# Finer memory key/value fills spread through the head loop, an earlier start on the output square sums, and narrower waits before the query and router products

A Trainium2 kernel in raw Bass, reviewed for correctness before it was run.

## The reference

~~~python
import jax, jax.numpy as jnp
from jax import lax
import numpy as np
D_MODEL = 1024
BATCH = 1
SEQ = 256
DEPTH = 1
CHUNK = 64
Q_BLOCK = 128
RMS_EPS = 1e-6
FOX_HEADS = 8
FOX_HEAD_DIM = 64
FOX_WIDTH = FOX_HEADS * FOX_HEAD_DIM
MLA_HEADS = 8
MLA_Q_LORA = 384
MLA_KV_LORA = 256
MLA_NOPE_DIM = 64
MLA_ROPE_DIM = 32
MLA_V_DIM = 64
MLA_WIDTH = MLA_HEADS * MLA_V_DIM
ROPE_BASE = 10000.0
MIX_WIDTH = FOX_WIDTH + MLA_WIDTH
IN_SIZES = (FOX_WIDTH, FOX_WIDTH, FOX_WIDTH, FOX_HEADS, MLA_Q_LORA, MLA_KV_LORA, MLA_ROPE_DIM)
IN_COLS = sum(IN_SIZES)
MEM_TOKENS = 256
MEM_HEADS = 4
MEM_HEAD_DIM = 128
MEM_WIDTH = MEM_HEADS * MEM_HEAD_DIM
N_EXPERTS = 32
TOP_K = 4
D_EXPERT = D_MODEL
SWIGLU_LIMIT = 7.0
SWIGLU_ALPHA = 1.702
kernel_name = 'hybrid_fox_mla_moe_stream_encoder'
def rmsnorm(x, g):
    xf = x.astype(jnp.float32)
    y = xf * lax.rsqrt(jnp.mean(xf * xf, axis=-1, keepdims=True) + RMS_EPS)
    return (y * g.astype(jnp.float32)).astype(x.dtype)
def rope_tables(seq_len):
    inv = 1.0 / (ROPE_BASE ** (jnp.arange(0, MLA_ROPE_DIM, 2, dtype=jnp.float32) / MLA_ROPE_DIM))
    ang = jnp.arange(seq_len, dtype=jnp.float32)[:, None] * inv[None, :]
    return jnp.cos(ang), jnp.sin(ang)
def apply_rope(x, cos, sin):
    half = x.shape[-1] // 2
    x1, x2 = x[..., :half], x[..., half:]
    cos = cos.astype(x.dtype)
    sin = sin.astype(x.dtype)
    return jnp.concatenate([x1 * cos - x2 * sin, x2 * cos + x1 * sin], axis=-1)
def to_heads(y, n_heads):
    b, s, _ = y.shape
    return y.reshape(b, s, n_heads, -1).transpose(0, 2, 1, 3)
def from_heads(y):
    b, h, s, d = y.shape
    return y.transpose(0, 2, 1, 3).reshape(b, s, h * d)
def frame_causal(t, s):
    return s <= t
def chunk_causal(t, s):
    return (s // CHUNK) <= (t // CHUNK)
def blocked_attention(q, k, v, mask_fn, decay=None):
    b, h, s_len, dk = q.shape
    dv = v.shape[-1]
    nb = s_len // Q_BLOCK
    scale = dk ** -0.5
    kpos = jnp.arange(s_len, dtype=jnp.int32)
    qb = q.reshape(b, h, nb, Q_BLOCK, dk).transpose(2, 0, 1, 3, 4)
    starts = jnp.arange(nb, dtype=jnp.int32) * Q_BLOCK
    if decay is None:
        xs = (qb, starts)
    else:
        xs = (qb, starts, decay.reshape(b, h, nb, Q_BLOCK).transpose(2, 0, 1, 3))
    def block(args):
        qi, start = args[0], args[1]
        tpos = start + jnp.arange(Q_BLOCK, dtype=jnp.int32)
        logits = jnp.einsum('bhqd,bhkd->bhqk', qi, k).astype(jnp.float32) * scale
        if decay is not None:
            logits = logits + (args[2][..., :, None] - decay[..., None, :])
        allowed = mask_fn(tpos[:, None], kpos[None, :])
        logits = jnp.where(allowed, logits, -jnp.inf)
        p = jax.nn.softmax(logits, axis=-1).astype(v.dtype)
        return jnp.einsum('bhqk,bhkd->bhqd', p, v)
    out = lax.map(block, xs)
    return out.transpose(1, 2, 0, 3, 4).reshape(b, h, s_len, dv)
def parallel_mixer(a, w_in, b_f, g_q_lat, w_uq, g_kv_lat, w_ukv, g_fox_out, g_mla_out, w_o, cos, sin):
    b, s_len, _ = a.shape
    points = np.cumsum(IN_SIZES)[:-1].tolist()
    proj = a @ w_in
    fq, fk, fv, f_logit, q_lat, kv_lat, k_rope = jnp.split(proj, points, axis=-1)
    log_f = jax.nn.log_sigmoid(f_logit.astype(jnp.float32) + b_f.astype(jnp.float32))
    decay = jnp.cumsum(log_f, axis=1).transpose(0, 2, 1)
    o_fox = blocked_attention(to_heads(fq, FOX_HEADS), to_heads(fk, FOX_HEADS),
                              to_heads(fv, FOX_HEADS), frame_causal, decay)
    o_fox = from_heads(o_fox)
    q = (rmsnorm(q_lat, g_q_lat) @ w_uq).reshape(b, s_len, MLA_HEADS, MLA_NOPE_DIM + MLA_ROPE_DIM)
    q_nope, q_pe = q[..., :MLA_NOPE_DIM], q[..., MLA_NOPE_DIM:]
    q_pe = apply_rope(q_pe, cos[:, None, :], sin[:, None, :])
    kv = (rmsnorm(kv_lat, g_kv_lat) @ w_ukv).reshape(b, s_len, MLA_HEADS, MLA_NOPE_DIM + MLA_V_DIM)
    k_nope, v = kv[..., :MLA_NOPE_DIM], kv[..., MLA_NOPE_DIM:]
    k_pe = apply_rope(k_rope, cos, sin)[:, :, None, :]
    k_pe = jnp.broadcast_to(k_pe, (b, s_len, MLA_HEADS, MLA_ROPE_DIM))
    q_full = jnp.concatenate([q_nope, q_pe], axis=-1).transpose(0, 2, 1, 3)
    k_full = jnp.concatenate([k_nope, k_pe], axis=-1).transpose(0, 2, 1, 3)
    o_mla = from_heads(blocked_attention(q_full, k_full, v.transpose(0, 2, 1, 3), chunk_causal))
    mixed = jnp.concatenate([rmsnorm(o_fox, g_fox_out), rmsnorm(o_mla, g_mla_out)], axis=-1)
    return mixed @ w_o
def memory_cross_attention(a, mem_n, w_q, w_kv, w_o):
    q = to_heads(a @ w_q, MEM_HEADS)
    kv = mem_n @ w_kv
    k = to_heads(kv[..., :MEM_WIDTH], MEM_HEADS)
    v = to_heads(kv[..., MEM_WIDTH:], MEM_HEADS)
    logits = jnp.einsum('bhqd,bhmd->bhqm', q, k).astype(jnp.float32) * (MEM_HEAD_DIM ** -0.5)
    p = jax.nn.softmax(logits, axis=-1).astype(v.dtype)
    o = jnp.einsum('bhqm,bhmd->bhqd', p, v)
    return from_heads(o) @ w_o
def moe_ffn(a, w_router, b_router, w_gate_up, b_gate_up, w_down, b_down):
    b, s_len, d = a.shape
    t = a.reshape(-1, d)
    logits = (t @ w_router + b_router).astype(jnp.float32)
    top_v, top_i = lax.top_k(logits, TOP_K)
    top_w = jax.nn.softmax(top_v, axis=-1)
    gates = jnp.sum(jax.nn.one_hot(top_i, N_EXPERTS, dtype=jnp.float32) * top_w[..., None], axis=1)
    gates = gates.astype(t.dtype)
    y = jnp.zeros_like(t)
    for e in range(N_EXPERTS):
        gu = t @ w_gate_up[e] + b_gate_up[e]
        gate = jnp.minimum(gu[:, :D_EXPERT], SWIGLU_LIMIT)
        up = jnp.clip(gu[:, D_EXPERT:], -SWIGLU_LIMIT, SWIGLU_LIMIT)
        act = gate * jax.nn.sigmoid(SWIGLU_ALPHA * gate) * (up + 1.0)
        y = y + gates[:, e:e + 1] * (act @ w_down[e] + b_down[e])
    return y.reshape(b, s_len, d)
def setup_inputs(seed: int = 0) -> dict:
    key = jax.random.key(seed)
    ks = jax.random.split(key, 26)
    L = DEPTH
    def normal(k, shape, scale):
        return jax.random.normal(k, shape, jnp.float32) * scale
    def gain(k, shape):
        return 1.0 + 0.02 * jax.random.normal(k, shape, jnp.float32)
    return {
        'x': normal(ks[0], (BATCH, SEQ, D_MODEL), 1.0),
        'mem': normal(ks[1], (BATCH, MEM_TOKENS, D_MODEL), 1.0),
        'g_mix': gain(ks[2], (L, D_MODEL)),
        'w_in': normal(ks[3], (L, D_MODEL, IN_COLS), D_MODEL ** -0.5),
        'b_f': jax.random.uniform(ks[4], (L, FOX_HEADS), jnp.float32, 1.0, 4.0),
        'g_q_lat': gain(ks[5], (L, MLA_Q_LORA)),
        'w_uq': normal(ks[6], (L, MLA_Q_LORA, MLA_HEADS * (MLA_NOPE_DIM + MLA_ROPE_DIM)), MLA_Q_LORA ** -0.5),
        'g_kv_lat': gain(ks[7], (L, MLA_KV_LORA)),
        'w_ukv': normal(ks[8], (L, MLA_KV_LORA, MLA_HEADS * (MLA_NOPE_DIM + MLA_V_DIM)), MLA_KV_LORA ** -0.5),
        'g_fox_out': gain(ks[9], (L, FOX_WIDTH)),
        'g_mla_out': gain(ks[10], (L, MLA_WIDTH)),
        'w_o': normal(ks[11], (L, MIX_WIDTH, D_MODEL), MIX_WIDTH ** -0.5),
        'g_mem_q': gain(ks[12], (L, D_MODEL)),
        'w_mem_q': normal(ks[13], (L, D_MODEL, MEM_WIDTH), D_MODEL ** -0.5),
        'g_mem_kv': gain(ks[14], (L, D_MODEL)),
        'w_mem_kv': normal(ks[15], (L, D_MODEL, 2 * MEM_WIDTH), D_MODEL ** -0.5),
        'w_mem_o': normal(ks[16], (L, MEM_WIDTH, D_MODEL), MEM_WIDTH ** -0.5),
        'g_ffn': gain(ks[17], (L, D_MODEL)),
        'w_router': normal(ks[18], (L, D_MODEL, N_EXPERTS), D_MODEL ** -0.5),
        'b_router': normal(ks[19], (L, N_EXPERTS), 0.01),
        'w_gate_up': normal(ks[20], (L, N_EXPERTS, D_MODEL, 2 * D_EXPERT), D_MODEL ** -0.5),
        'b_gate_up': normal(ks[21], (L, N_EXPERTS, 2 * D_EXPERT), 0.02),
        'w_down': normal(ks[22], (L, N_EXPERTS, D_EXPERT, D_MODEL), D_EXPERT ** -0.5),
        'b_down': normal(ks[23], (L, N_EXPERTS, D_MODEL), 0.02),
        'g_final': gain(ks[24], (D_MODEL,)),
    }
def reference(x, mem, g_mix, w_in, b_f, g_q_lat, w_uq, g_kv_lat, w_ukv, g_fox_out, g_mla_out, w_o,
              g_mem_q, w_mem_q, g_mem_kv, w_mem_kv, w_mem_o, g_ffn, w_router, b_router,
              w_gate_up, b_gate_up, w_down, b_down, g_final):
    cos, sin = rope_tables(x.shape[1])
    h = x
    for l in range(DEPTH):
        h = h + parallel_mixer(rmsnorm(h, g_mix[l]), w_in[l], b_f[l], g_q_lat[l], w_uq[l],
                               g_kv_lat[l], w_ukv[l], g_fox_out[l], g_mla_out[l], w_o[l], cos, sin)
        h = h + memory_cross_attention(rmsnorm(h, g_mem_q[l]), rmsnorm(mem, g_mem_kv[l]),
                                       w_mem_q[l], w_mem_kv[l], w_mem_o[l])
        h = h + moe_ffn(rmsnorm(h, g_ffn[l]), w_router[l], b_router[l], w_gate_up[l],
                        b_gate_up[l], w_down[l], b_down[l])
    return rmsnorm(h, g_final)
_drawn_inputs = setup_inputs
def setup_inputs(seed=0):
    import zlib
    import numpy as np
    out = dict(_drawn_inputs(seed))
    spreads = {}
    factors = {'g_mem_q': 6.537,
     'g_mem_kv': 4.009,
     'b_gate_up': 18.581,
     'b_down': 21.229,
     'g_final': 8.163,
     'g_ffn': 4.355,
     'b_router': 6.22}
    for name, (base, spread) in spreads.items():
        noise = np.random.default_rng([zlib.crc32(name.encode()), seed]).standard_normal(out[name].shape)
        drawn = base * np.exp(spread * noise) if base else spread * noise
        out[name] = __import__('jax').numpy.asarray(drawn.astype(out[name].dtype))
    for name, factor in factors.items():
        out[name] = (out[name] * factor).astype(out[name].dtype)
    return out
~~~

## The kernel before

This version passed the check below.

Parts that the change does not touch are left out, as marked.

~~~python
from contextlib import ExitStack
import numpy as np
import concourse.bass as bass
from concourse import mybir
F32 = mybir.dt.float32
I32 = mybir.dt.int32
ALU = mybir.AluOpType
ACT = mybir.ActivationFunctionType
AX = mybir.AxisListType.X
P = 128
D = 1024
S = 256
TT = S // P
DC = D // P
EPS = 1e-6
HEADS = 8
DH = 64
ROPE = 32
HALF = ROPE // 2
DQ = DH + ROPE
QL, KL = 384, 256
REST = HEADS + QL + KL + ROPE
MEM_HEADS = 4
MD = 128
E = 32
TOPK = 4
SEATS = 64
AHEAD = 4
LIMIT, ALPHA = 7.0, 1.702
MASKED = -1e30
C_ID, C_TRI, C_FOX, C_MLA, C_SEAT, C_COS, C_SIN = 0, 128, 640, 1024, 1408, 1536, 1568
C_AUG, C_DEL, C_ONE, C_LIM, C_END = 1600, 1604, 1608, 1609, 1612
GAINS = (("g_mix", 8), ("g_q_lat", 3), ("g_kv_lat", 2), ("g_fox_out", 4), ("g_mla_out", 4),
         ("g_mem_q", 8), ("g_mem_kv", 8), ("g_ffn", 8))
G_AT = {}
for _n, _c in GAINS:
    G_AT[_n] = sum(c for _, c in GAINS[:len(G_AT)])
G_ALL = sum(c for _, c in GAINS)
def constants():
# ... lines 40 to 43 left out
    c[:, C_TRI:C_TRI + 2 * S] = tri.reshape(TT, P, S).transpose(1, 0, 2).reshape(P, TT * S)
    for at, ok in ((C_FOX, tok[None, :] <= tok[:, None]), (C_MLA, tok[None, :] // 64 <= tok[:, None] // 64)):
        m = np.where(ok, 0.0, MASKED).astype(np.float32)
        c[:, at:at + P] = m[:P, :P]
        c[:, at + P:at + P + S] = m[P:, :]
    c[:, C_SEAT:C_SEAT + P] = np.tile(np.arange(SEATS), P // SEATS)
    inv = (1.0 / (np.float32(10000.0) ** (np.arange(0, ROPE, 2, dtype=np.float32) / ROPE))).astype(np.float32)
    ang = tok.astype(np.float32)[:, None] * inv[None, :]
    for at, f in ((C_COS, np.cos), (C_SIN, np.sin)):
        c[:, at:at + TT * HALF] = f(ang).astype(np.float32).reshape(TT, P, HALF).transpose(1, 0, 2).reshape(P, -1)
    for base in (0, 64):
        lo, hi = slice(base, base + 8), slice(base + 32, base + 40)
        c[hi, C_AUG] = 8.0
        c[lo, C_AUG + 1] = -8.0
        c[lo, C_AUG + 2] = 1.0
        c[hi, C_AUG + 3] = 1.0
        for pair in range(HEADS // 2):
            h = 2 * pair + base // 64
            c[base + h, C_DEL + pair] = c[base + 32 + h, C_DEL + pair] = 1.0
    c[:, C_ONE] = 1.0
    c[:, C_LIM:C_LIM + 3] = (SEATS, 2 * SEATS, 3 * SEATS)
    return c
def fills():
    order = [("gT", 0)]
    def stage(name, n):
        order.extend((name, i) for i in range(n))
    stage("xT", 4)
    stage("rest", 4)
    stage("v", 2)
    stage("qk", 4)
    stage("latT", 3)
    stage("decay", 1)
    stage("uq", 4)
    stage("ukv", 4)
    stage("mqT", 4)
    stage("mkT", 4)
    stage("memT", 4)
    for i in range(2 * HEADS + 3):
        if i < 2 * HEADS:
            order.append(("S", i))
        if 2 <= i < 2 * HEADS + 2:
            order.append(("T", i - 2))
        if i >= 3:
            order.append(("PV", i - 3))
        if i in (2, 5, 8, 11):
            order.append(("memkv", (i - 2) // 3))
    stage("oss", 1)
    stage("wo", 8)
    stage("h1T", 4)
    stage("mq", 2)
    for i in range(MEM_HEADS + 3):
        if i < MEM_HEADS:
            order.append(("cS", i))
        if 2 <= i < MEM_HEADS + 2:
            order.append(("cT", i - 2))
        if i >= 3:
            order.append(("cPV", i - 3))
    stage("mo", 4)
    stage("h2T", 4)
    stage("router", 1)
    stage("rank", 1)
    return order
ORDER = fills()
FILL = {key: n for n, key in enumerate(ORDER)}
BANKS = 8
Y0 = len(ORDER)
Y_BANK = [(Y0 + i) % BANKS for i in range(4)]
X_BANK, A_BANK, B_BANK, D_BANK = [(Y0 + 4 + i) % BANKS for i in range(4)]
GATHER_BANK = (X_BANK, B_BANK)
def layer_kernel(nc, A, out):
    with ExitStack() as ctx:
        def sb(name, width, dt=F32):
            return ctx.enter_context(nc.sbuf_tensor(name, [P, width], dt))
        def sem(name):
            return ctx.enter_context(nc.semaphore(name))
        bank = [ctx.enter_context(nc.psum_tensor(f"bank{i}", [P, 512], F32)) for i in range(BANKS)]
        SLOT = 4096
# ... lines 121 to 141 left out
        nit = sb("nit", 1, I32)
        def v3(t, a, at=0, n=None, rows=slice(None)):
            n = n or t.shape[1] - at
            return t[rows, at:at + n].rearrange("p (a b) -> p a b", a=a)
# ... lines 146 to 170 left out
        fz = slots[:, 5 * SLOT + 3328:5 * SLOT + 3328 + 64].rearrange("p (k t h) -> p k t h", k=4, t=TT)
        def slot(c, a, n, at=0):
            return slots[:, c * SLOT + at:c * SLOT + at + n].rearrange("p (a b) -> p a b", a=a)
        w_qk = slot(0, DC, DC * 1024)
# ... lines 175 to 258 left out
        def wait_drained(eng, name, i=0):
            n = FILL[(name, i)]
            eng.wait_ge(drained[n % BANKS], n // BANKS + 1)
        def fill_sem(name, i=0):
            return filled[FILL[(name, i)] % BANKS]
        def drain_sem(name, i=0):
            return drained[FILL[(name, i)] % BANKS]
        def dram(name, pat, **kw):
# ... lines 267 to 269 left out
        def _(sp):
            def load(name, dst, src):
                sp.dma_start(dst, src).then_inc(loaded[name], 16)
            w_in = dram("w_in", "o (c p) n -> p (o c) n", p=P)
            load("x", h_v, dram("x", "b (t p) d -> p (b t) d", p=P))
            at = 0
            for name, n in GAINS:
                load("gains", graw[at:at + n, :], dram(name, "o (c q) -> (o c) q", q=P))
                at += n
            load("cst", cst[:, :], A["constants"])
            load("w_rest", w_rest, w_in[:, :, 1536:1536 + REST])
# ... lines 281 to 286 left out
            load("mem", mem_v, dram("mem", "b (t p) d -> p (b t) d", p=P))
            load("w_r", v3(wr, DC), dram("w_router", "o (c p) n -> p (o c) n", p=P))
            wait_filled(sp, "qk", 3)
            load("w_mkv", w_mkv, dram("w_mem_kv", "o (c p) n -> p (o c) n", p=P))
            load("w_mq", w_mq, dram("w_mem_q", "o (c p) n -> p (o c) n", p=P))
            wait_filled(sp, "uq", 3)
            load("w_o", w_o, dram("w_o", "o (c p) n -> p (o c) n", p=P))
            wait_filled(sp, "S", HEADS - 1)
            load("w_mo", w_mo, dram("w_mem_o", "o (c p) n -> p (o c) n", p=P))
            w_gu = dram("w_gate_up", "o e (c p) n -> p (o e) c n", p=P)
            w_dn = dram("w_down", "o e (c p) n -> p (o e) c n", p=P)
            def load_rows(dst, src, arrived):
                sp.dma_start(dst, src.rearrange("p o c n -> p (o c) n")).then_inc(arrived, 16)
            def rows(k):
                return slice(4 * k, 4 * k + 4)
            def load_gate(k, p, e):
                load_rows(w_gate[p][k], w_gu[:, bass.ds(e, 1), rows(k), 0:D], gate_loaded[p][k])
            def load_up(k, p, e):
                load_rows(w_up[p][k], w_gu[:, bass.ds(e, 1), rows(k), D:2 * D], (up_loaded[p], up1_loaded)[k])
            def load_down(k, e):
                load_rows(w_down[k], w_dn[:, bass.ds(e, 1), rows(k), :], down_loaded[k])
            wait_filled(sp, "memkv", 3)
            load_gate(0, 0, 0)
            load_gate(1, 0, 0)
            wait_filled(sp, "wo", 7)
            load("b_gu", bgu, dram("b_gate_up", "o e (q n) -> (o e q) n", q=4))
            load_up(1, 0, 0)
            load_down(0, 0)
            wait_filled(sp, "mq", 1)
            load_up(0, 0, 0)
            wait_filled(sp, "cPV", MEM_HEADS - 1)
            load("b_down", bdown, dram("b_down", "o e n -> (o e) n"))
            wait_filled(sp, "mo", 3)
            load_down(1, 0)
            load_gate(0, 1, 1)
            load_gate(1, 1, 1)
            wait_filled(sp, "router", 0)
            load_up(0, 1, 1)
            sp.wait_ge(rounds_ready, 1)
            more_pairs = sp.value_load(nit[0:1, 0:1], min_val=E // 2 - 1, max_val=S // SEATS * E // 2 - 1)
            def refill(used, count, load_piece, *where):
                sp.wait_ge(used, count)
                sp.nop(nofuse=True)
                load_piece(*where)
            def single_pieces(g, p, e):
# ... lines 332 to 334 left out
            def double_pieces(g, p, e):
                refill(gate_used, g + 1, load_gate, 0, p, e)
                refill(gate_full, g + 1, load_gate, 1, p, e)
                refill(up_used, g + 1, load_up, 0, p, e)
            with sp.Fori(0, AHEAD) as pair:
                for p in range(2):
                    g = 2 * pair + p
# ... lines 342 to 350 left out
            for t in range(TT):
                sp.wait_ge(out_ready, t + 1)
                sp.dma_start(out.rearrange("b (t p) d -> p (b t) d", p=P)[:, t, :], xn_v[:, t, :]).then_inc(stored, 16)
            sp.wait_ge(stored, 16 * TT)
        @block.tensor
        def _(pe):
            def transposes(name, i, blocks):
                b = wait_bank(pe, name, i)
                for col, rows, src in blocks:
                    last = nc.tensor.transpose(b[0:rows, col:col + src.shape[0]], src, ident[0:src.shape[0], 0:src.shape[0]])
                last.then_inc(fill_sem(name, i), 1)
            def rows_to_T(name, src):
                for i in range(4):
                    transposes(name, i, [(256 * c + 128 * t, P, src[:, t, (2 * i + c) * P:(2 * i + c + 1) * P])
                                         for c in range(2) for t in range(TT)])
            def product(name, i, parts, b=None):
                for o, l, r, first, stop in parts:
                    mm = nc.tensor.matmul(o, l, r, start=first, stop=stop)
                mm.then_inc(fill_sem(name, i), 1)
            def contract(o, ls, rs):
                n = len(ls)
                return [(o, ls[k], rs[k], k == 0, k == n - 1) for k in range(n)]
            pe.wait_ge(loaded["cst"], 16)
            pe.wait_ge(loaded["gains"], 16 * len(GAINS))
            transposes("gT", 0, [(0, P, graw[0:G_ALL, :])])
            pe.wait_ge(normed["x"], TT)
# ... lines 377 to 430 left out
            def scores(i):
                b = wait_bank(pe, "S", i)
                parts = []
                for o, q0, n in ((0, 0, P), (P, P, S)):
                    if i < HEADS:
                        r = slice(64 * (i % 2), 64 * (i % 2) + 64)
                        a = slice(64 * (i % 2), 64 * (i % 2) + 40)
                        ls = [qfT[r, i // 2, q0:q0 + P], augL[a, i // 2, q0:q0 + P]]
                        rs = [kfT[r, i // 2, 0:n], aug_right[a, 0:n]]
                    else:
                        ls, rs = [qmT[:, i - HEADS, q0:q0 + P]], [kmT[:, i - HEADS, 0:n]]
                    parts += contract(b[:, o:o + n], ls, rs)
                product("S", i, parts)
            def head_out(i):
                wait_drained(pe, "T", i)
                b = wait_bank(pe, "PV", i)
                v = vf_v if i < HEADS else vm_v
                h, r = i % HEADS, slice(64 * (i % 2), 64 * (i % 2) + 64)
                product("PV", i, [(b[r, 0:S], v[:, 0, h * DH:(h + 1) * DH], probT[:, i % 2, 0:S], True, False),
                                  (b[r, P:S], v[:, 1, h * DH:(h + 1) * DH], probT[:, i % 2, S:S + P], False, True)])
            for i in range(4):
                wait_drained(pe, "qk", i)
            for t in range(TT):
                wait_drained(pe, "v", t)
            pe.wait_ge(aug_ready, 2)
            for i in range(2 * HEADS + 3):
                if i < 2 * HEADS:
                    if i == HEADS:
                        for j in range(4):
                            wait_drained(pe, "mqT", j)
                            wait_drained(pe, "mkT", j)
                            wait_drained(pe, "ukv", j)
                    scores(i)
                if 2 <= i < 2 * HEADS + 2:
                    j = i - 2
                    pe.wait_ge(prob_ready, j + 1)
                    transposes("T", j, [(P * k, P, logit[:, j % 3, P * k:P * (k + 1)]) for k in range(3)])
                if i >= 3:
                    head_out(i - 3)
                if i in (2, 5, 8, 11):
                    n = (i - 2) // 3
                    if n == 0:
                        pe.wait_ge(loaded["w_mkv"], 16)
                        for j in range(4):
                            wait_drained(pe, "memT", j)
                    b = wait_bank(pe, "memkv", n)
                    parts = []
                    if n < 2:
                        for j in range(2):
                            f = 2 * n + j
                            parts += contract(b[:, j * S:(j + 1) * S], [w_mkv[:, c, f * P:(f + 1) * P] for c in range(DC)],
                                              [aT_v[:, c, :] for c in range(DC)])
                    else:
                        t = n - 2
                        parts = contract(b[:, :], [aT_v[:, c, t * P:(t + 1) * P] for c in range(DC)],
                                         [w_mkv[:, c, 512:1024] for c in range(DC)])
                    product("memkv", n, parts)
            for i in range(2 * HEADS):
                wait_drained(pe, "PV", i)
            b = wait_bank(pe, "oss")
            parts = []
            for grp in range(2):
                for t in range(TT):
                    parts += contract(b[:, 2 * grp + t:2 * grp + t + 1],
                                      [sq_v[:, 4 * grp + c, t * P:(t + 1) * P] for c in range(4)], [one] * 4)
            product("oss", 0, parts)
            pe.wait_ge(loaded["w_o"], 16)
            for t in range(TT):
                for grp in range(2):
                    for n in range(2):
                        i = 4 * t + 2 * grp + n
                        b = wait_bank(pe, "wo", i)
                        product("wo", i, contract(b[:, :], [oT_v[:, 4 * grp + c, t * P:(t + 1) * P] for c in range(4)],
                                                  [w_o[:, 4 * grp + c, n * 512:(n + 1) * 512] for c in range(4)]))
            for i in (2, 3, 6, 7):
                wait_drained(pe, "wo", i)
            rows_to_T("h1T", h_v)
            for i in range(4):
                wait_drained(pe, "h1T", i)
            pe.wait_ge(loaded["w_mq"], 16)
            for i in range(2):
                b = wait_bank(pe, "mq", i)
                parts = []
                for j in range(2):
                    f = 2 * i + j
                    parts += contract(b[:, j * S:(j + 1) * S], [w_mq[:, c, f * P:(f + 1) * P] for c in range(DC)],
                                      [aT_v[:, c, :] for c in range(DC)])
                product("mq", i, parts)
            for i in range(2):
                wait_drained(pe, "mq", i)
            for i in range(4):
                wait_drained(pe, "memkv", i)
            for i in range(MEM_HEADS + 3):
                if i < MEM_HEADS:
                    b = wait_bank(pe, "cS", i)
                    product("cS", i, [(b[:, t * S:(t + 1) * S], mq[:, i, t * P:(t + 1) * P], mk[:, i, :], True, True)
                                      for t in range(TT)])
                if 2 <= i < MEM_HEADS + 2:
                    j = i - 2
                    pe.wait_ge(cprob_ready, j + 1)
                    transposes("cT", j, [(k * S + t * P, P, logit[:, j % 3, t * S + k * P:t * S + (k + 1) * P])
                                         for k in range(TT) for t in range(TT)])
                if i >= 3:
                    j = i - 3
                    wait_drained(pe, "cT", j)
                    b = wait_bank(pe, "cPV", j)
                    product("cPV", j, contract(b[:, 0:S], [mv[:, k, j * MD:(j + 1) * MD] for k in range(TT)],
                                               [probT[:, j % 2, k * S:(k + 1) * S] for k in range(TT)]))
            for i in range(MEM_HEADS):
                wait_drained(pe, "cPV", i)
            pe.wait_ge(loaded["w_mo"], 16)
            for t in range(TT):
                for n in range(2):
                    b = wait_bank(pe, "mo", 2 * t + n)
                    product("mo", 2 * t + n, contract(b[:, :], [moT[:, c, t * P:(t + 1) * P] for c in range(MEM_HEADS)],
                                                      [w_mo[:, c, n * 512:(n + 1) * 512] for c in range(MEM_HEADS)]))
            for i in range(4):
                wait_drained(pe, "mo", i)
            rows_to_T("h2T", h_v)
            for i in range(4):
                wait_drained(pe, "h2T", i)
            pe.wait_ge(loaded["w_r"], 16)
            b = wait_bank(pe, "router")
            parts = []
            for t in range(TT):
                parts += contract(b[:, t * E:(t + 1) * E], [aT_v[:, c, t * P:(t + 1) * P] for c in range(DC)],
                                  [wr[:, c * E:(c + 1) * E] for c in range(DC)])
            product("router", 0, parts)
            pe.wait_ge(sel_ready, 1)
            b = wait_bank(pe, "rank")
            product("rank", 0, contract(b[:, 0:E], [tri[:, 0, 0:P]], [sel[:, 0, :]])
                    + contract(b[:, E:2 * E], [tri[:, t, P:S] for t in range(TT)], [sel[:, t, :] for t in range(TT)])
                    + contract(b[0:1, 2 * E:3 * E], [one] * TT, [sel[:, t, :] for t in range(TT)]))
            wait_drained(pe, "rank")
            for i in range(BANKS - 1):
                n = Y0 + i
                pe.wait_ge(drained[n % BANKS], n // BANKS)
            def gather(k):
                for c in range(4):
                    for t in range(TT):
                        mm = nc.tensor.matmul(bank[GATHER_BANK[k]][:, c * P:(c + 1) * P],
                                              xn_v[:, t, (4 * k + c) * P:(4 * k + c + 1) * P],
                                              oh[:, t, :], start=(t == 0), stop=(t == TT - 1))
                mm.then_inc(gathered, 1)
            pe.wait_ge(seats_ready, 1)
            pe.wait_ge(normed["h2"], TT)
# ... lines 577 to 579 left out
            for t in range(TT):
                mm = nc.tensor.transpose(bank[D_BANK][0:E, t * P:(t + 1) * P], gates[:, t, :], ident)
            mm.then_inc(gatesT_full, 1)
            pe.wait_ge(gatesT_ready, 1)
            pe.wait_ge(loaded["b_down"], 16)
            for i in range(4):
                t, n = i // 2, i % 2
                nc.tensor.matmul(bank[Y_BANK[i]][:, :], gatesT[:, t * P:(t + 1) * P], bdown[0:E, n * 512:(n + 1) * 512],
                                 start=True, stop=False, skip_group_check=True)
            def half_rows(b, lhsT, w, arrived, count, used, full, first=True):
                for c in range(DC):
                    if c % (DC // 2) == 0:
# ... lines 592 to 595 left out
                    if c == DC // 2 - 1:
                        mm.then_inc(used, 1)
                mm.then_inc(full, 1)
            def gate_or_up(u, p, b, w, arrived, count, used, full):
                for n in range(2):
# ... lines 601 to 613 left out
            with pe.Fori(0, n_pairs) as pair:
                for p in range(2):
# ... lines 616 to 626 left out
                    for t in range(TT):
                        mm = nc.tensor.transpose(bank_d[:, t * P:(t + 1) * P], ohg[:, p, t, :], ident)
                    mm.then_inc(back_full, 1)
                    if p == 0:
                        scatter(1, 0)
# ... lines 632 to 635 left out
                    for j in range(4):
                        mm = nc.tensor.transpose(bank_a[:, j * P:(j + 1) * P], act_rows[:, j * P:(j + 1) * P], ident)
                    mm.then_inc(actT_full, 1)
                    if p == 0:
                        scatter(1, 1)
# ... lines 641 to 650 left out
        def _(dve):
            V = nc.vector
# ... lines 653 to 666 left out
            def scaled_T(name, gain, i):
                b = wait_filled(dve, name, i)
                for j in range(2):
                    c = 2 * i + j
                    last = V.tensor_scalar(aT_v[:, c, :], b[:, j * S:(j + 1) * S], gT[:, gain + c:gain + c + 1], None, ALU.mult)
                last.then_inc(drain_sem(name, i), 1)
            normalise("x", h_v, xn_v)
            b = wait_filled(dve, "gT")
            V.tensor_copy(gT[:, :], b[:, 0:G_ALL]).then_inc(drain_sem("gT"), 1)
            wait_drained(dve, "gT")
            scaled_T("xT", G_AT["g_mix"], 0)
            scaled_T("xT", G_AT["g_mix"], 2)
            for t in range(TT):
                b = wait_filled(dve, "rest", 2 * t)
                V.tensor_copy(lat[:, t, 0:340], b[:, 0:340]).then_inc(drain_sem("rest", 2 * t), 1)
            dve.wait_ge(loaded["b_f"], 16)
            for t in range(TT):
# ... lines 684 to 706 left out
            for t in range(TT):
                b = wait_filled(dve, "v", t)
                V.tensor_copy(vf_v[:, t, :], b[:, :]).then_inc(drain_sem("v", t), 1)
            for i in range(2):
                b = wait_filled(dve, "qk", i)
                V.tensor_copy(qkf[:, i * 512:(i + 1) * 512], b[:, :]).then_inc(drain_sem("qk", i), 1)
            normalise("mem", mem_v, mem_v)
            for i in range(3):
                b = wait_filled(dve, "latT", i)
                for j in range(2 if i < 2 else 1):
                    c = 2 * i + j
                    g = G_AT["g_q_lat"] + c
                    last = V.tensor_scalar(latT[:, c, :], b[:, j * S:(j + 1) * S], gT[:, g:g + 1], None, ALU.mult)
                last.then_inc(drain_sem("latT", i), 1)
            b = wait_filled(dve, "decay")
            link(V.tensor_scalar(aug_base, b[:, 0:S], cst[:, C_AUG:C_AUG + 1], cst[:, C_AUG + 1:C_AUG + 2], ALU.mult, ALU.add))
            V.tensor_scalar(aug_right, b[:, 0:S], cst[:, C_AUG + 2:C_AUG + 3], cst[:, C_AUG + 3:C_AUG + 4], ALU.mult,
                            ALU.add).then_inc(drain_sem("decay"), 1)
            wait_drained(dve, "decay")
            dve.sem_inc(aug_ready, 1)
# ... lines 727 to 743 left out
            for t in range(TT):
                for n in range(2):
# ... lines 746 to 748 left out
                    V.tensor_copy(vm_v[:, t, 256 * n:256 * (n + 1)].rearrange("p (h d) -> p h d", h=4),
                                  bv[:, :, DH:]).then_inc(drain_sem("ukv", 2 * t + n), 1)
            for i in range(4):
                wait_drained(dve, "uq", i)
# ... lines 753 to 763 left out
            for i in range(4):
                b = wait_filled(dve, "mkT", i)
                V.tensor_copy(kmT[:, 2 * i:2 * i + 2, :], b[0:DQ, :].rearrange("p (h s) -> p h s", h=2)).then_inc(drain_sem("mkT", i), 1)
            wait_filled(dve, "qk", 3)
            for i in (0, 2):
                scaled_T("memT", G_AT["g_mem_kv"], i)
            def head_max(i):
                b = wait_filled(dve, "S", i)
                if i >= 3:
                    wait_filled(dve, "T", i - 3)
                l = logit[:, i % 3, :]
                mask = C_FOX if i < HEADS else C_MLA
                V.scalar_tensor_tensor(out=l[:, 0:384], in0=b[:, 0:384], scalar=(DH if i < HEADS else DQ) ** -0.5,
                                       in1=cst[:, mask:mask + 384], op0=ALU.mult, op1=ALU.add).then_inc(drain_sem("S", i), 1)
                wait_drained(dve, "S", i)
                V.reduce_max(mx[:, i % 3, 0:1], l[:, 0:P], AX)
                link(V.reduce_max(mx[:, i % 3, 1:2], l[:, P:384], AX))
                V.tensor_scalar(nmx[:, i % 3, :], mx[:, i % 3, :], -1.0, None, ALU.mult).then_inc(max_ready, 1)
            def head_probs(i):
                dve.wait_ge(exp_ready, i + 1)
                l = logit[:, i % 3, :]
                link(V.reciprocal(rden[:, i % 3, :], den[:, i % 3, :]))
                V.tensor_scalar(l[:, 0:P], l[:, 0:P], rden[:, i % 3, 0:1], None, ALU.mult)
                V.tensor_scalar(l[:, P:384], l[:, P:384], rden[:, i % 3, 1:2], None, ALU.mult).then_inc(prob_ready, 1)
            for i in range(4):
                wait_filled(dve, "mqT", i)
            for i in range(2 * HEADS + 1):
                if i < 2 * HEADS:
                    head_max(i)
                if i >= 1:
                    head_probs(i - 1)
                if i in (3, 6, 9, 12):
                    n = (i - 3) // 3
                    b = wait_filled(dve, "memkv", n)
                    V.tensor_copy(qkt[:, n * 512:(n + 1) * 512], b[:, :]).then_inc(drain_sem("memkv", n), 1)
            b = wait_filled(dve, "oss")
            V.tensor_scalar(o_ssq, b[:, 0:4], 1.0 / 512, EPS, ALU.mult, ALU.add).then_inc(drain_sem("oss"), 1)
            wait_drained(dve, "oss")
            dve.sem_inc(meansq["o"], 1)
            dve.wait_ge(rooted["o"], 1)
            link(V.reciprocal(o_rstd, o_ssq))
            for t in range(TT):
                for grp in range(2):
                    for n in range(2):
                        i = 4 * t + 2 * grp + n
                        b = wait_filled(dve, "wo", i)
                        if grp == 1:
                            wait_drained(dve, "wo", i - 2)
                        hs = h_v[:, t, n * 512:(n + 1) * 512]
                        V.scalar_tensor_tensor(out=hs, in0=b[:, :], scalar=o_rstd[:, 2 * grp + t:2 * grp + t + 1], in1=hs,
                                               op0=ALU.mult, op1=ALU.add).then_inc(drain_sem("wo", i), 1)
            for i in (0, 2):
                scaled_T("h1T", G_AT["g_mem_q"], i)
            dve.wait_ge(sumsq["h1"], TT)
            inverse_rms("h1", ssq, D, rms, rstd)
            V.tensor_scalar(q_scale, rstd, MD ** -0.5, None, ALU.mult).then_inc(inv_root["h1"], 1)
            link(V.tensor_scalar(q_neg, rstd, -(MD ** -0.5), None, ALU.mult))
            b = wait_filled(dve, "mq", 0)
            V.tensor_copy(latr[:, 0:512], b[:, :]).then_inc(drain_sem("mq", 0), 1)
            for i in range(MEM_HEADS + 1):
                if i < MEM_HEADS:
                    b = wait_filled(dve, "cS", i)
                    link(V.tensor_reduce(mx[:, i % 3, :], b[:, :].rearrange("p (t s) -> p t s", t=TT), AX, ALU.max))
# ... lines 827 to 835 left out
            for i in range(4):
                t, n = i // 2, i % 2
                b = wait_filled(dve, "mo", i)
                hs = h_v[:, t, n * 512:(n + 1) * 512]
                V.tensor_tensor(hs, b[:, :], hs, ALU.add).then_inc(drain_sem("mo", i), 1)
            for i in (0, 2):
                scaled_T("h2T", G_AT["g_ffn"], i)
            normalise("h2", h_v, xn_v)
            b = wait_filled(dve, "router")
            dve.wait_ge(loaded["b_r"], 16)
            for t in range(TT):
                last = V.scalar_tensor_tensor(out=lg[:, t, :], in0=b[:, t * E:(t + 1) * E], scalar=rstd[:, t:t + 1],
                                              in1=brt[:, :], op0=ALU.mult, op1=ALU.add)
            last.then_inc(drain_sem("router"), 1)
            wait_drained(dve, "router")
            for t in range(TT):
                last = V.max(topv[:, t, :], lg[:, t, :])
# ... lines 853 to 898 left out
            select(0, 0)
            V.reduce_max(cntmax, b[0:1, 2 * E:3 * E], AX).then_inc(drain_sem("rank"), 1)
            wait_drained(dve, "rank")
            link(V.tensor_scalar(over, cst[0:1, C_LIM:C_LIM + 3], cntmax, None, ALU.is_lt))
# ... lines 903 to 913 left out
            LINKS = 3
            with dve.Fori(0, n_pairs) as pair:
                for p in range(2):
# ... lines 917 to 919 left out
                    def chain(ins):
                        at[0] += 1
                        ins.then_inc(moe_chain, 1)
                        dve.wait_ge(moe_chain, pair * (2 * LINKS) + at[0])
                    dve.wait_ge(gate_full, g + 1)
                    V.tensor_scalar(zg, bank[A_BANK][:, :], LIMIT, None, ALU.min).then_inc(gate_ready, 1)
# ... lines 926 to 955 left out
        def _(pool):
            wait_filled(pool, "cPV", MEM_HEADS - 1)
            nc.gpsimd.memset(back[:, 1, :], 0.0)
            nc.gpsimd.memset(res[:, 1, :], 0.0).then_inc(res_ready, 1)
        @block.scalar
        def _(act):
            A_ = nc.scalar.activation
# ... lines 963 to 976 left out
            def scaled_T(name, gain, i):
                b = wait_filled(act, name, i)
                for j in range(2):
                    c = 2 * i + j
                    last = A_(aT_v[:, c, :], b[:, j * S:(j + 1) * S], ACT.Copy, scale=gT[:, gain + c:gain + c + 1])
                last.then_inc(drain_sem(name, i), 1)
            act.wait_ge(loaded["x"], 16)
            squares("x", h_v, xn_v)
# ... lines 985 to 990 left out
            for t in range(TT):
                b = wait_filled(act, "rest", 2 * t + 1)
                A_(lat[:, t, 340:680], b[:, 0:340], ACT.Copy).then_inc(drain_sem("rest", 2 * t + 1), 1)
            for i in range(4):
                wait_drained(act, "rest", i)
# ... lines 996 to 1007 left out
            for i in (2, 3):
                b = wait_filled(act, "qk", i)
                A_(qkf[:, i * 512:(i + 1) * 512], b[:, :], ACT.Copy).then_inc(drain_sem("qk", i), 1)
            act.wait_ge(sumsq["mem"], TT)
            root("mem", rms)
            second_tile("mem", mem_v, mem_v)
            for i in range(4):
                t, n = i // 2, i % 2
                b = wait_filled(act, "uq", i)
                A_(qt[:, t, n * 384:(n + 1) * 384], b[:, 0:384], ACT.Copy).then_inc(drain_sem("uq", i), 1)
            for i in range(4):
                b = wait_filled(act, "mqT", i)
                A_(qmT[:, 2 * i:2 * i + 2, :], b[0:DQ, :].rearrange("p (h s) -> p h s", h=2), ACT.Copy).then_inc(drain_sem("mqT", i), 1)
            for i in (1, 3):
                scaled_T("memT", G_AT["g_mem_kv"], i)
            for i in range(2 * HEADS + 3):
# ... lines 1024 to 1030 left out
                if 2 <= i < 2 * HEADS + 2:
                    j = i - 2
                    b = wait_filled(act, "T", j)
                    if j >= 2:
                        wait_filled(act, "PV", j - 2)
                    A_(probT[:, j % 2, 0:384], b[:, 0:384], ACT.Copy).then_inc(drain_sem("T", j), 1)
                if i >= 3:
                    j = i - 3
                    b = wait_filled(act, "PV", j)
                    if j == 0:
                        wait_filled(act, "memT", 3)
# ... lines 1042 to 1044 left out
                    A_(oT_v[r, j // 2, :], b[r, 0:S], ACT.Copy, scale=gT[r, g:g + 1])
                    A_(sq_v[r, j // 2, :], b[r, 0:S], ACT.Square).then_inc(drain_sem("PV", j), 1)
            root("o", o_ssq)
            wait_filled(act, "oss")
            for i in (2, 3, 6, 7):
                wait_drained(act, "wo", i)
# ... lines 1051 to 1053 left out
            root("h1", rms)
            b = wait_filled(act, "mq", 1)
            A_(latr[:, 512:1024], b[:, :], ACT.Copy).then_inc(drain_sem("mq", 1), 1)
            act.wait_ge(inv_root["h1"], 1)
            for i in range(MEM_HEADS + 3):
                if i < MEM_HEADS:
# ... lines 1060 to 1063 left out
                    for t in range(TT):
                        last = A_(logit[:, i % 3, t * S:(t + 1) * S], b[:, t * S:(t + 1) * S], ACT.Exp,
                                  bias=nmx[:, i % 3, t:t + 1], scale=q_scale[:, t:t + 1], accum_out=den[:, i % 3, t:t + 1])
                    last.then_inc(drain_sem("cS", i), 1)
                    wait_drained(act, "cS", i)
                    act.sem_inc(cexp_ready, 1)
                if 2 <= i < MEM_HEADS + 2:
                    j = i - 2
                    b = wait_filled(act, "cT", j)
                    if j >= 2:
                        wait_filled(act, "cPV", j - 2)
                    A_(probT[:, j % 2, :], b[:, :], ACT.Copy).then_inc(drain_sem("cT", j), 1)
                if i >= 3:
                    j = i - 3
                    b = wait_filled(act, "cPV", j)
                    A_(moT[:, j, :], b[:, 0:S], ACT.Copy).then_inc(drain_sem("cPV", j), 1)
            for i in range(4):
                wait_drained(act, "mo", i)
# ... lines 1082 to 1107 left out
def kernel(**inputs):
# ... lines 1109 to 1112 left out
    for name, a in dict(inputs, constants=constants()).items():
        a = np.ascontiguousarray(a)
        arrays[f"in_{name}"] = a
        access[name] = nc.dram_tensor(f"in_{name}", a.shape, mybir.dt.from_np(a.dtype), kind="ExternalInput").ap()
    out = nc.dram_tensor("out", (1, S, D), F32, kind="ExternalOutput").ap()
# ... lines 1118 to 1121 left out
~~~

## The change

The change shortens stalls of the tensor engine between phases. The memory key/value projection is cut from four 512-column fills into eight 256-column fills, placed after every second head, so that it fills gaps in the attention loop. The square sums for the two output norms start before the last head is finished: `square_sums` handles seven of the eight feature chunks at `i == 2 * HEADS + 1`, and only chunk 7 remains after the loop. The `mq` and `router` products now wait for each transposed chunk as they reach it, instead of for all four beforehand.

~~~diff
--- before.py
+++ after.py
@@ -62,8 +62,9 @@
             c[base + h, C_DEL + pair] = c[base + 32 + h, C_DEL + pair] = 1.0
     c[:, C_ONE] = 1.0
     c[:, C_LIM:C_LIM + 3] = (SEATS, 2 * SEATS, 3 * SEATS)
     return c
+MEMKV_AT = tuple(range(2, 2 * HEADS + 1, 2))
 def fills():
     order = [("gT", 0)]
     def stage(name, n):
         order.extend((name, i) for i in range(n))
@@ -84,11 +85,12 @@
         if 2 <= i < 2 * HEADS + 2:
             order.append(("T", i - 2))
         if i >= 3:
             order.append(("PV", i - 3))
-        if i in (2, 5, 8, 11):
-            order.append(("memkv", (i - 2) // 3))
-    stage("oss", 1)
+        if i in MEMKV_AT:
+            order.append(("memkv", MEMKV_AT.index(i)))
+        if i == 2 * HEADS + 1:
+            order.append(("oss", 0))
     stage("wo", 8)
     stage("h1T", 4)
     stage("mq", 2)
     for i in range(MEM_HEADS + 3):
@@ -304,9 +306,9 @@
             def load_up(k, p, e):
                 load_rows(w_up[p][k], w_gu[:, bass.ds(e, 1), rows(k), D:2 * D], (up_loaded[p], up1_loaded)[k])
             def load_down(k, e):
                 load_rows(w_down[k], w_dn[:, bass.ds(e, 1), rows(k), :], down_loaded[k])
-            wait_filled(sp, "memkv", 3)
+            wait_filled(sp, "memkv", len(MEMKV_AT) - 1)
             load_gate(0, 0, 0)
             load_gate(1, 0, 0)
             wait_filled(sp, "wo", 7)
             load("b_gu", bgu, dram("b_gate_up", "o e (q n) -> (o e q) n", q=4))
@@ -447,8 +449,14 @@
                 v = vf_v if i < HEADS else vm_v
                 h, r = i % HEADS, slice(64 * (i % 2), 64 * (i % 2) + 64)
                 product("PV", i, [(b[r, 0:S], v[:, 0, h * DH:(h + 1) * DH], probT[:, i % 2, 0:S], True, False),
                                   (b[r, P:S], v[:, 1, h * DH:(h + 1) * DH], probT[:, i % 2, S:S + P], False, True)])
+            def square_sums(b, pairs, grp):
+                for t in range(TT):
+                    for c in pairs:
+                        mm = nc.tensor.matmul(b[:, 2 * grp + t:2 * grp + t + 1], sq_v[:, c, t * P:(t + 1) * P], one,
+                                              start=(c % 4 == 0), stop=(c % 4 == 3), skip_group_check=True)
+                return mm
             for i in range(4):
                 wait_drained(pe, "qk", i)
             for t in range(TT):
                 wait_drained(pe, "v", t)
@@ -466,35 +474,32 @@
                     pe.wait_ge(prob_ready, j + 1)
                     transposes("T", j, [(P * k, P, logit[:, j % 3, P * k:P * (k + 1)]) for k in range(3)])
                 if i >= 3:
                     head_out(i - 3)
-                if i in (2, 5, 8, 11):
-                    n = (i - 2) // 3
+                if i in MEMKV_AT:
+                    n = MEMKV_AT.index(i)
                     if n == 0:
                         pe.wait_ge(loaded["w_mkv"], 16)
                         for j in range(4):
                             wait_drained(pe, "memT", j)
                     b = wait_bank(pe, "memkv", n)
-                    parts = []
-                    if n < 2:
-                        for j in range(2):
-                            f = 2 * n + j
-                            parts += contract(b[:, j * S:(j + 1) * S], [w_mkv[:, c, f * P:(f + 1) * P] for c in range(DC)],
-                                              [aT_v[:, c, :] for c in range(DC)])
+                    if n < MEM_HEADS:
+                        parts = contract(b[:, 0:S], [w_mkv[:, c, n * P:(n + 1) * P] for c in range(DC)],
+                                         [aT_v[:, c, :] for c in range(DC)])
                     else:
-                        t = n - 2
-                        parts = contract(b[:, :], [aT_v[:, c, t * P:(t + 1) * P] for c in range(DC)],
-                                         [w_mkv[:, c, 512:1024] for c in range(DC)])
+                        t, at = (n - MEM_HEADS) // 2, 512 + (n % 2) * 256
+                        parts = contract(b[:, 0:256], [aT_v[:, c, t * P:(t + 1) * P] for c in range(DC)],
+                                         [w_mkv[:, c, at:at + 256] for c in range(DC)])
                     product("memkv", n, parts)
-            for i in range(2 * HEADS):
+                if i == 2 * HEADS + 1:
+                    for j in range(2 * HEADS - 2):
+                        wait_drained(pe, "PV", j)
+                    ss = wait_bank(pe, "oss")
+                    square_sums(ss, range(0, 4), 0)
+                    square_sums(ss, range(4, 7), 1)
+            for i in (2 * HEADS - 2, 2 * HEADS - 1):
                 wait_drained(pe, "PV", i)
-            b = wait_bank(pe, "oss")
-            parts = []
-            for grp in range(2):
-                for t in range(TT):
-                    parts += contract(b[:, 2 * grp + t:2 * grp + t + 1],
-                                      [sq_v[:, 4 * grp + c, t * P:(t + 1) * P] for c in range(4)], [one] * 4)
-            product("oss", 0, parts)
+            square_sums(ss, range(7, 8), 1).then_inc(fill_sem("oss"), 1)
             pe.wait_ge(loaded["w_o"], 16)
             for t in range(TT):
                 for grp in range(2):
                     for n in range(2):
@@ -504,22 +509,22 @@
                                                   [w_o[:, 4 * grp + c, n * 512:(n + 1) * 512] for c in range(4)]))
             for i in (2, 3, 6, 7):
                 wait_drained(pe, "wo", i)
             rows_to_T("h1T", h_v)
-            for i in range(4):
-                wait_drained(pe, "h1T", i)
             pe.wait_ge(loaded["w_mq"], 16)
             for i in range(2):
                 b = wait_bank(pe, "mq", i)
-                parts = []
                 for j in range(2):
                     f = 2 * i + j
-                    parts += contract(b[:, j * S:(j + 1) * S], [w_mq[:, c, f * P:(f + 1) * P] for c in range(DC)],
-                                      [aT_v[:, c, :] for c in range(DC)])
-                product("mq", i, parts)
+                    for c in range(DC):
+                        if f == 0 and c % 2 == 0:
+                            wait_drained(pe, "h1T", c // 2)
+                        mm = nc.tensor.matmul(b[:, j * S:(j + 1) * S], w_mq[:, c, f * P:(f + 1) * P], aT_v[:, c, :],
+                                              start=(c == 0), stop=(c == DC - 1))
+                mm.then_inc(fill_sem("mq", i), 1)
             for i in range(2):
                 wait_drained(pe, "mq", i)
-            for i in range(4):
+            for i in range(len(MEMKV_AT)):
                 wait_drained(pe, "memkv", i)
             for i in range(MEM_HEADS + 3):
                 if i < MEM_HEADS:
                     b = wait_bank(pe, "cS", i)
@@ -546,17 +551,17 @@
                                                       [w_mo[:, c, n * 512:(n + 1) * 512] for c in range(MEM_HEADS)]))
             for i in range(4):
                 wait_drained(pe, "mo", i)
             rows_to_T("h2T", h_v)
-            for i in range(4):
-                wait_drained(pe, "h2T", i)
             pe.wait_ge(loaded["w_r"], 16)
             b = wait_bank(pe, "router")
-            parts = []
-            for t in range(TT):
-                parts += contract(b[:, t * E:(t + 1) * E], [aT_v[:, c, t * P:(t + 1) * P] for c in range(DC)],
-                                  [wr[:, c * E:(c + 1) * E] for c in range(DC)])
-            product("router", 0, parts)
+            for t in range(TT):
+                for c in range(DC):
+                    if t == 0 and c % 2 == 0:
+                        wait_drained(pe, "h2T", c // 2)
+                    mm = nc.tensor.matmul(b[:, t * E:(t + 1) * E], aT_v[:, c, t * P:(t + 1) * P], wr[:, c * E:(c + 1) * E],
+                                          start=(c == 0), stop=(c == DC - 1))
+            mm.then_inc(fill_sem("router"), 1)
             pe.wait_ge(sel_ready, 1)
             b = wait_bank(pe, "rank")
             product("rank", 0, contract(b[:, 0:E], [tri[:, 0, 0:P]], [sel[:, 0, :]])
                     + contract(b[:, E:2 * E], [tri[:, t, P:S] for t in range(TT)], [sel[:, t, :] for t in range(TT)])
@@ -786,17 +791,17 @@
                 V.tensor_scalar(l[:, 0:P], l[:, 0:P], rden[:, i % 3, 0:1], None, ALU.mult)
                 V.tensor_scalar(l[:, P:384], l[:, P:384], rden[:, i % 3, 1:2], None, ALU.mult).then_inc(prob_ready, 1)
             for i in range(4):
                 wait_filled(dve, "mqT", i)
-            for i in range(2 * HEADS + 1):
+            for i in range(2 * HEADS + 2):
                 if i < 2 * HEADS:
                     head_max(i)
-                if i >= 1:
+                if 1 <= i <= 2 * HEADS:
                     head_probs(i - 1)
-                if i in (3, 6, 9, 12):
-                    n = (i - 3) // 3
+                if i - 1 in MEMKV_AT:
+                    n = MEMKV_AT.index(i - 1)
                     b = wait_filled(dve, "memkv", n)
-                    V.tensor_copy(qkt[:, n * 512:(n + 1) * 512], b[:, :]).then_inc(drain_sem("memkv", n), 1)
+                    V.tensor_copy(qkt[:, n * 256:(n + 1) * 256], b[:, 0:256]).then_inc(drain_sem("memkv", n), 1)
             b = wait_filled(dve, "oss")
             V.tensor_scalar(o_ssq, b[:, 0:4], 1.0 / 512, EPS, ALU.mult, ALU.add).then_inc(drain_sem("oss"), 1)
             wait_drained(dve, "oss")
             dve.sem_inc(meansq["o"], 1)
~~~

## The check

The check is the build for the chip, then a run in the instruction-level simulator with its race detector on. The run must end, and the outputs must be finite and agree with the reference within bounds. The ways it can end:

A. it passes
B. a data race: two accesses to the same memory (SBUF, PSUM or DRAM) that nothing orders, a PSUM bank conflict among them
C. a semaphore race: a wait that different increments can meet, or an increment or clear that is not ordered with a wait and can change what the wait sees
D. deadlock or hang: instructions wait on each other for ever, whether the build finds the cycle, the simulator stops, or the run times out
E. NaN or inf turns up in an output or on the way
F. wrong values: finite, but they differ from the reference by more than the check allows
G. a read of memory that was never written or still holds another tile's data, or an access out of bounds
H. the build refuses the kernel: no space, an operand or instruction that the hardware rules do not allow, or a check of the builder such as low-precision accumulation
I. the chip stops the program with an error

## The review, before the run

**1. PSUM accumulation in the `oss` bank (least trusted).** The old code finished each column before opening the next: four matmuls with `start` on the first, through `contract`. The new code leaves groups open across calls.

The calls run in this order on one bank:
- `square_sums(ss, range(0, 4), 0)`: column 0 takes c=0..3 and closes, then column 1 does the same. This is safe.
- `square_sums(ss, range(4, 7), 1)`: column 2 (t=0) takes c=4 with `start=True`, then c=5 and c=6, and stays open. Column 3 (t=1) then takes c=4 with `start=(c % 4 == 0)`, which is true again.
- `square_sums(range(7, 8), 1)`: column 2, then column 3, each with `start=False`.

The Trainium skill's PSUM page says that a starting matmul clears the written-bits, not the data, over the whole 2 KiB bank on every quadrant it writes. All these outputs cover 128 partitions, so column 3's start at c=4 also clears the bits of column 2.

The c=7 matmul into column 2 then finds its bit clear and overwrites. Column 2 ends with chunk 7 alone instead of chunks 4 to 7. Column 3 is correct, because no start follows its own. `skip_group_check=True` silences the check that concerns open groups and does not change the bits.

Column 2 is `2 * grp + t` with grp=1, t=0: the MLA norm of tokens 0–127. Its mean square comes from 128 of 512 features but is still multiplied by `1.0 / 512`. It is therefore about a quarter of the true value, and `o_rstd` is about twice too large.

The `wo` drain multiplies the MLA half by that scalar, so `h_v` for the first 128 tokens gets a doubled MLA contribution. That contribution has a standard deviation near 0.7 per element. The error passes through cross attention, can change the router's top four, and reaches the output. All values stay finite.

**2. Ordering around `oss`.** Chunks 0–6 are heads 0–13, and `for j in range(2 * HEADS - 2)` waits for exactly those drains. Heads 14 and 15 are waited for before chunk 7. The fill increment sits on the last matmul, and DVE reads only after it. There is no race on `sq_v` or the bank.

**3. Fill order and bank counts.** PE issues S, T, PV, memkv, oss in the order `fills()` lists.
- Fills are S0=39, memkv0=43, memkv7=91, PV14=93, oss=94, PV15=95, wo=96–103.
- `oss` needs S15 (86) drained, and PV15 needs T13 (87).
- S5 (51) needs memkv0 (43), which DVE drains at i=3. S7 needs memkv1, drained at i=5, and so on to S15.
- PV14 needs memkv6, drained at i=15. wo3 needs memkv7, drained at i=17, which the DVE range now includes.
- None of these drains depends on the fill that waits for it, so there is no cycle.

**4. Final bank rotation.** `Y0` moves from 128 to 132. The rank fill is 131, bank 3, which is still `D_BANK`. The seven waits on `drained[n % BANKS]` use computed counts, which stay correct.

**5. memkv layout.** Keys n=0..3 land at `n * 256`. Values n=4..7 land at 1024, 1280, 1536 and 1792, matching t and the column half. Each `qkt` region is written no earlier than before. PE waits for all eight drains before `cS`.

**6. Buffer reuse.** The first gate loads wait for memkv 7. `aT_v` is rewritten only after the `h1T` fills, which PE issues after the memkv matmuls.

**7. `mq` and `router`.** Waits at c=0, 2, 4, 6 cover chunk pairs 0–3, each before its first read. Later products follow in PE order. Each column's group closes before the next starts.

Everything except the `oss` accumulation closes. A simulator that follows the written-bits should show the lost partial sum as wrong numbers with no earlier complaint.

Chances: A 8%, B 3%, C 2%, D 3%, E 1%, F 77%, G 2%, H 3%, I 1%.

Forecast: F

## The result

The version gave wrong values.

~~~text
output 0 (1, 256, 1024): relative error 8.050e-01 (under 2e-2 is asked for); farthest at (0, 106, 153): 19.768566131591797 for -32.602447509765625
~~~

## The repair

A later version passed the same check. Against the failing version:

~~~diff
--- before.py
+++ after.py
@@ -444,24 +444,22 @@
                     parts += contract(b[:, o:o + n], ls, rs)
                 product("S", i, parts)
             def head_out(i):
                 wait_drained(pe, "T", i)
                 b = wait_bank(pe, "PV", i)
                 v = vf_v if i < HEADS else vm_v
                 h, r = i % HEADS, slice(64 * (i % 2), 64 * (i % 2) + 64)
                 product("PV", i, [(b[r, 0:S], v[:, 0, h * DH:(h + 1) * DH], probT[:, i % 2, 0:S], True, False),
                                   (b[r, P:S], v[:, 1, h * DH:(h + 1) * DH], probT[:, i % 2, S:S + P], False, True)])
-            def square_sums(b, pairs, grp):
-                for t in range(TT):
-                    for c in pairs:
-                        mm = nc.tensor.matmul(b[:, 2 * grp + t:2 * grp + t + 1], sq_v[:, c, t * P:(t + 1) * P], one,
-                                              start=(c % 4 == 0), stop=(c % 4 == 3), skip_group_check=True)
-                return mm
+            def square_sums(b, pairs, at):
+                return [part for t in range(TT)
+                        for part in contract(b[:, at + t:at + t + 1], [sq_v[:, c, t * P:(t + 1) * P] for c in pairs],
+                                             [one] * len(pairs))]
             for i in range(4):
                 wait_drained(pe, "qk", i)
             for t in range(TT):
                 wait_drained(pe, "v", t)
             pe.wait_ge(aug_ready, 2)
             for i in range(2 * HEADS + 3):
                 if i < 2 * HEADS:
                     if i == HEADS:
                         for j in range(4):
@@ -488,23 +486,23 @@
                     else:
                         t, at = (n - MEM_HEADS) // 2, 512 + (n % 2) * 256
                         parts = contract(b[:, 0:256], [aT_v[:, c, t * P:(t + 1) * P] for c in range(DC)],
                                          [w_mkv[:, c, at:at + 256] for c in range(DC)])
                     product("memkv", n, parts)
                 if i == 2 * HEADS + 1:
                     for j in range(2 * HEADS - 2):
                         wait_drained(pe, "PV", j)
                     ss = wait_bank(pe, "oss")
-                    square_sums(ss, range(0, 4), 0)
-                    square_sums(ss, range(4, 7), 1)
+                    for o, l, r, first, stop in square_sums(ss, range(0, 4), 0) + square_sums(ss, range(4, 7), 2):
+                        nc.tensor.matmul(o, l, r, start=first, stop=stop)
             for i in (2 * HEADS - 2, 2 * HEADS - 1):
                 wait_drained(pe, "PV", i)
-            square_sums(ss, range(7, 8), 1).then_inc(fill_sem("oss"), 1)
+            product("oss", 0, square_sums(ss, range(7, 8), 4))
             pe.wait_ge(loaded["w_o"], 16)
             for t in range(TT):
                 for grp in range(2):
                     for n in range(2):
                         i = 4 * t + 2 * grp + n
                         b = wait_bank(pe, "wo", i)
                         product("wo", i, contract(b[:, :], [oT_v[:, 4 * grp + c, t * P:(t + 1) * P] for c in range(4)],
                                                   [w_o[:, 4 * grp + c, n * 512:(n + 1) * 512] for c in range(4)]))
             for i in (2, 3, 6, 7):
@@ -796,19 +794,21 @@
                 if i < 2 * HEADS:
                     head_max(i)
                 if 1 <= i <= 2 * HEADS:
                     head_probs(i - 1)
                 if i - 1 in MEMKV_AT:
                     n = MEMKV_AT.index(i - 1)
                     b = wait_filled(dve, "memkv", n)
                     V.tensor_copy(qkt[:, n * 256:(n + 1) * 256], b[:, 0:256]).then_inc(drain_sem("memkv", n), 1)
             b = wait_filled(dve, "oss")
-            V.tensor_scalar(o_ssq, b[:, 0:4], 1.0 / 512, EPS, ALU.mult, ALU.add).then_inc(drain_sem("oss"), 1)
+            link(V.tensor_scalar(o_ssq, b[:, 0:4], 1.0 / 512, EPS, ALU.mult, ALU.add))
+            V.scalar_tensor_tensor(out=o_ssq[:, 2:4], in0=b[:, 4:6], scalar=1.0 / 512, in1=o_ssq[:, 2:4], op0=ALU.mult,
+                                   op1=ALU.add).then_inc(drain_sem("oss"), 1)
             wait_drained(dve, "oss")
             dve.sem_inc(meansq["o"], 1)
             dve.wait_ge(rooted["o"], 1)
             link(V.reciprocal(o_rstd, o_ssq))
             for t in range(TT):
                 for grp in range(2):
                     for n in range(2):
                         i = 4 * t + 2 * grp + n
                         b = wait_filled(dve, "wo", i)
~~~

## Which parts matter

Each of these was run through the same check:

- the repair without its part at lines 805 to 805 (from `V.tensor_scalar(o_ssq, b[:, 0:4], 1.0 / 512, EPS, ALU.mult, ALU.add).t`) of the failing version: gave wrong values, as before

## Why

The fault is in the helper `square_sums` and the way it was called for the second group.

`oss` is one PSUM bank with four one-column outputs, at `2 * grp + t`. The second group was split over two calls: `square_sums(ss, range(4, 7), 1)` inside the loop and `square_sums(ss, range(7, 8), 1)` after it. The helper loops over `t` outside and `c` inside, with `start=(c % 4 == 0)`.

The matmuls for `grp` 1 therefore run in this order:

| Column | Chunk | start | Effect |
|---|---|---|---|
| 2 | 4 | True | overwrites, sets the bit |
| 2 | 5, 6 | False | add |
| 3 | 4 | True | clears the written-bits of the whole bank, overwrites column 3 |
| 3 | 5, 6 | False | add |
| 2 | 7 | False | finds the bit clear and overwrites |
| 3 | 7 | False | finds the bit set and adds |

The Trainium skill's PSUM page gives the rule. A starting matmul clears the bits, not the data, over the 2 KiB bank on every quadrant it writes. These outputs fill all 128 partitions, so no quadrant is spared.

Columns 0, 1 and 3 are right. Column 2 keeps only chunk 7.

Column 2 is the MLA mean square of tokens 0–127. It holds 128 of 512 features but is still multiplied by `1.0 / 512`, so it is about a quarter of its true value. `o_rstd` is then about twice too large. The `wo` drain adds roughly double the MLA half into `h_v`, which later stages use. The result is finite and wrong. The farthest element, at `(0, 106, 153)`, is in one of the tokens that column 2 serves.

The old code was safe because `contract` finished each column before the next one started. A later start then cleared the bits of columns that needed no further adds.

The repair gives chunk 7 columns of its own. `square_sums(ss, range(4, 7), 2)` closes its two groups in columns 2 and 3, and `product("oss", 0, square_sums(ss, range(7, 8), 4))` writes columns 4 and 5 as single matmuls with `start` and `stop` set. No group is open when another starts, so a cleared bit costs nothing. On VectorE, the added `scalar_tensor_tensor` scales `b[:, 4:6]` and adds it to `o_ssq[:, 2:4]`. The new `link(...)` around the first instruction orders that read of `o_ssq` after its write.

This is a cure. It does not hide a check: it also drops `skip_group_check=True`, which was in the failing version. By its name the flag skips a check, so removing it alone should not change the sums; that was not run.

The two halves of the repair belong together. The run without the VectorE part still gave wrong values. By the code, chunk 7 then sits unread in columns 4 and 5, and both MLA columns hold 384 of 512 features. The tensor-engine part was not left out in any run shown.

The eight `memkv` fills, the new fill order and the per-chunk waits before `mq` and `router` are unchanged in the version that passed, so they did not cause the failure.

The evidence does not settle how the error divides between the norm itself and changed expert choices, so the figure 8.050e-01 is not derived here. No run shows column 2 directly.

## On a chip

Yes, it would do harm on a chip: the first group's partial sum would be overwritten and the output would be wrong with no error raised. This rests on the Trainium skill's PSUM page, which reports exactly this for two open groups in one bank and quadrant as measured on trn2; the kernel itself was not run on a chip here.

## The review in hindsight

The review was right in letter and cause. The deciding step was to write out the `start` flag of each matmul across the two calls, and to see that "column 3's start at c=4 also clears the bits of column 2" while column 2 still had chunk 7 to come. It then followed column 2 to `1.0 / 512` and to tokens 0–127, which fits the farthest element being at token 106.

Its reading of `skip_group_check=True` fits the result: the run ended in wrong values, with no complaint shown about the open groups. The places it closed by count, namely the fill numbers, the `memkv` drains and the narrower waits, all stayed in the version that passed. No real flaw shows in it.

## What to carry to other kernels

When an accumulation is split so that part runs early and the rest later, list every matmul with a start flag that falls in the same PSUM bank and quadrants between the first and last matmul of each group. Disjoint columns do not protect an open group, because a start clears the written-bits of the whole bank on those quadrants. One remedy, the one that passed here, is to close each part as its own group in its own columns before another group starts in that bank and quadrants, and to add the parts as they are evacuated. Treat a flag that skips the group check as a reason to do this listing by hand.
